# A change to a kernel

A Trainium2 kernel in raw Bass. Each change is traced through the code before it is run; then its result is given, and at the end why.

## The inputs

From the reference program:

~~~python
D_MODEL = 1024
BATCH = 1
SEQ = 512
DEPTH = 1
GRID_W = 64
CTX_LEN = 256
N_DIR = 2
N_MOD = 6
NORM_EPS = 1e-6
RWKV_HEAD = 64
RWKV_HEADS = 8
D_RWKV = RWKV_HEADS * RWKV_HEAD
LORA_W = 64
LORA_A = 64
LORA_G = 128
RWKV_COLS = 3 * D_RWKV + LORA_W + LORA_A + LORA_G
GN_EPS = 64e-5
MLSTM_HEADS = 4
MLSTM_DQK = 64
MLSTM_DV = 128
D_MLSTM_QK = MLSTM_HEADS * MLSTM_DQK
D_MLSTM = MLSTM_HEADS * MLSTM_DV
MLSTM_CHUNK = 64
IN_SIZES = (RWKV_COLS, 2 * D_MLSTM_QK, D_MLSTM, N_DIR * MLSTM_HEADS, N_DIR * MLSTM_HEADS, D_MLSTM, D_MODEL, D_MODEL)
IN_COLS = RWKV_COLS + 2 * D_MLSTM_QK + 2 * D_MLSTM + 2 * N_DIR * MLSTM_HEADS + 2 * D_MODEL
PEER_HEADS = 8
N_KEYS = 128
N_EXPERTS = N_KEYS * N_KEYS
PEER_TOPK = 16
PEER_QDIM = 256
KEY_DIM = PEER_QDIM // 2
PEER_BLOCK = 128
kernel_name = "hybrid_rwkv7_mlstm_peer_dit_layer"
~~~

The reference program's inputs, by name, type and shape:

~~~text
x: float32 [1, 512, 1024]
c: float32 [1, 1024]
ctx: float32 [1, 256, 1024]
c_ctx: float32 [1024]
ada_w: float32 [1, 1024, 6144]
ada_b: float32 [1, 6144]
norm1_g: float32 [1, 1024]
w_in: float32 [1, 1024, 5392]
rwkv_conv: float32 [1, 3, 1792]
rwkv_w0: float32 [1, 2, 512]
rwkv_w_up: float32 [1, 2, 64, 512]
rwkv_a0: float32 [1, 2, 512]
rwkv_a_up: float32 [1, 2, 64, 512]
rwkv_g_up: float32 [1, 128, 512]
rwkv_k_k: float32 [1, 512]
rwkv_k_a: float32 [1, 512]
rwkv_r_k: float32 [1, 512]
rwkv_ln_w: float32 [1, 512]
rwkv_ln_b: float32 [1, 512]
mlstm_conv: float32 [1, 3, 512]
mlstm_i_b: float32 [1, 2, 4]
mlstm_f_b: float32 [1, 2, 4]
mlstm_norm_g: float32 [1, 512]
w_branch_a: float32 [1, 512, 1024]
w_branch_b: float32 [1, 512, 1024]
w_out: float32 [1, 1024, 1024]
norm2_g: float32 [1, 1024]
peer_wq: float32 [1, 1024, 2048]
peer_keys: float32 [1, 8, 2, 128, 128]
peer_u: float32 [1, 16384, 1024]
peer_v: float32 [1, 16384, 1024]
final_g: float32 [1024]
~~~

## The kernel

This version passes the check below. Parts that the changes do not touch are left out, as marked.

~~~python
from contextlib import ExitStack
import numpy as np
import concourse.bass as bass
from concourse import mybir
F32 = mybir.dt.float32
F32R = mybir.dt.float32r
U32 = mybir.dt.uint32
ALU = mybir.AluOpType
ACT = mybir.ActivationFunctionType
AX = mybir.AxisListType
P = 128
D = 1024
KT = D // P
TX, TC = 512, 256
# ... lines 15 to 21 left out
PAIRS = 4
# ... lines 23 to 30 left out
PH, NK, TOPK = 8, 128, 16
class Count:
    def __init__(self, eng, sem):
        self.eng, self.sem, self.n = eng, sem, 0
# ... lines 35 to 40 left out
        self.sem, self.names = sem, list(names)
# ... lines 42 to 53 left out
class Buffers:
# ... lines 55 to 60 left out
    def clear_semaphores(self, nc):
        nc.clear_and_free_semaphores(self.used)
        self.used = []
        nc.all_engine_barrier()
def alloc(nc, ctx, side="left"):
    def sb(name, shape, dt=F32):
        return ctx.enter_context(nc.sbuf_tensor(name, shape, dt, side=side))
# ... lines 68 to 76 left out
def phase_front(nc, a, b, h_dram):
    with ExitStack() as ctx:
        sb = alloc(nc, ctx)
        def sem(name):
            return b.semaphore(nc, name)
        def psum(name, shape):
            return ctx.enter_context(nc.psum_tensor(name, shape, F32))
# ... lines 84 to 105 left out
        sq = flat_v[:, 0:4 * (TX + TC)].rearrange("p (s n t) -> p s n t", s=2, n=2)
# ... lines 107 to 112 left out
        small_in, x_in, h_out, const_in, conv_in = sem("fr_small"), sem("fr_x"), sem("fr_h_out"), sem("fr_const"), sem("fr_conv")
# ... lines 114 to 118 left out
        scaled, h_hi, h_lo, h_done = sem("fr_scaled"), sem("fr_h_hi"), sem("fr_h_lo"), sem("fr_h_done")
# ... lines 120 to 132 left out
        block = ctx.enter_context(nc.Block())
        @block.sync
        def _(sp):
            sp.dma_start(cc[:], a["cc"]).then_inc(small_in, 16)
            sp.dma_start(b.ident[:], a["ident"]).then_inc(small_in, 16)
            sp.dma_start(g1[:], a["norm1_g"]).then_inc(small_in, 16)
            sp.dma_start(bias[:], a["ada_b"]).then_inc(small_in, 16)
# ... lines 140 to 198 left out
        def _(act):
            act.wait_ge(small_in, 64)
# ... lines 201 to 208 left out
            for p in range(pairs):
                if p >= 2:
                    act.wait_ge(sum_mm, p - 1)
                for lo, hi in halves:
                    src = (xc if lo else xx)[:, 2 * p:2 * p + 2]
                    m = act.activation(sq[:, p % 2, :, lo:hi], src, ACT.Square)
# ... lines 215 to 227 left out
            def high(j):
                act.wait_ge(scaled, 2 * j + 2)
# ... lines 230 to 266 left out
        def _(pe):
            pe.wait_ge(silu_done, 1)
            pe.wait_ge(small_in, 64)
# ... lines 270 to 284 left out
            for p in range(pairs):
                pe.wait_ge(paired, p + 1)
                pe.matmul(ps_x[:, 0], b.ones[:], sq[:, p % 2, 0, 0:TX], start=(p == 0), stop=(p == pairs - 1))
                pe.matmul(ps_c[0][:, 0:TC], b.ones[:], sq[:, p % 2, 0, TX:], start=(p == 0),
# ... lines 289 to 325 left out
        def _(v):
            link = Count(v, dve)
            v.wait_ge(small_in, 64)
# ... lines 329 to 334 left out
            for p in range(pairs):
                v.wait_ge(sq_done, p + 1)
                v.tensor_tensor(sq[:, p % 2, 0], sq[:, p % 2, 0], sq[:, p % 2, 1], ALU.add).then_inc(paired, 1)
# ... lines 338 to 355 left out
            def scale_by(k):
                for s, (lo, hi) in enumerate(halves):
                    v.scalar_tensor_tensor(out=h[:, k, TX:] if s else xx[:, k], in0=(xc if s else xx)[:, k, :],
                                           scalar=scale[:, s, k:k + 1],
                                           in1=rs[:, lo:hi], op0=ALU.mult, op1=ALU.mult).then_inc(scaled, 1)
# ... lines 361 to 434 left out
def phase_rwkv_features(nc, a, b, f, T, tag):
    nch = T // C
    with ExitStack() as ctx:
        sb = alloc(nc, ctx)
        def sem(name):
            return b.semaphore(nc, name + tag)
# ... lines 441 to 447 left out
        ps = [ctx.enter_context(nc.psum_tensor(f"ps_rf{k}" + tag, [P, 512], F32)) for k in range(4)]
        ps_n = [ctx.enter_context(nc.psum_tensor(f"ps_rn{k}" + tag, [P, 512], F32)) for k in range(PAIRS)]
# ... lines 450 to 455 left out
        block = ctx.enter_context(nc.Block())
# ... lines 457 to 561 left out
def phase_rwkv_scan(nc, a, b, f, T, tag, need_out):
    nch = T // C
    with ExitStack() as ctx:
        sb = alloc(nc, ctx)
        def sem(name):
            return b.semaphore(nc, name + tag)
# ... lines 568 to 577 left out
        psw = [[ctx.enter_context(nc.psum_tensor(f"ps_rs{g}{k}" + tag, [P, 2, 512], F32)) for k in range(2)]
               for g in range(2)]
        pe_names = ["Q", "K", "T", "V"] + [x + str(s) for s in LEVELS for x in ("X", "Y", "YT")
                                           if x + str(s) != f"Y{LEVELS[-1]}"] + ["R", "U"] + ["O"] * need_out + ["S"]
# ... lines 582 to 596 left out
        block = ctx.enter_context(nc.Block())
# ... lines 598 to 801 left out
        def _(v):
# ... lines 803 to 817 left out
            def body(i, more):
# ... lines 819 to 850 left out
                for g in range(2):
                    pe_s[g].wait(v, i, "S")
# ... lines 853 to 883 left out
def phase_rwkv_output(nc, a, b, h_dram, mg):
    f = b.fX
    with ExitStack() as ctx:
        sb = alloc(nc, ctx)
        def sem(name):
            return b.semaphore(nc, name)
        g_up = sb("g_up", [P, D_RWKV])
        vecs = b.rwo_vecs
        sq = sb("rwo_sq", [P, 2, PAIRS, TX])
        bonus = sb("rwo_bonus", [P, PAIRS, TX])
        gd = sb("rwo_gd", [P, TX])
        ps = [ctx.enter_context(nc.psum_tensor(f"ps_ro{k}", [P, TX], F32)) for k in range(8)]
        vec_in, tanh_done, gd_done = sem("rwo_in"), sem("rwo_tanh"), sem("rwo_gd_done")
        bonus_in, mean_mm, centred, squared = sem("rwo_bonus_in"), sem("rwo_mean"), sem("rwo_centred"), sem("rwo_squared")
        var_mm, rooted, inverse, gate_mm, evac, dve = (
            sem("rwo_var"), sem("rwo_root"), sem("rwo_inverse"), sem("rwo_gate"), sem("rwo_evac"), sem("rwo_dve"))
        h_in, h_hi, h_lo = [sem(f"mg_h_in{k}") for k in range(2)], sem("mg_h_hi"), sem("mg_h_lo")
        block = ctx.enter_context(nc.Block())
# ... lines 902 to 923 left out
        def _(act):
            act.activation(gd[:], f[:, 13, :], ACT.Tanh, scale=0.5).then_inc(tanh_done, 1)
            for n, (z, c) in enumerate(units):
                act.wait_ge(centred, n + 1)
                act.activation(sq[:, z, c], b.rwo[:, z, c], ACT.Square).then_inc(squared, 1)
# ... lines 929 to 934 left out
            for n, (z, c) in enumerate(units):
                act.wait_ge(var_mm, n + 1)
                act.activation(sq[:, z, c], ps[n % 4][:], ACT.Ln, bias=b.eps[:, 1:2], scale=1.0 / C).then_inc(rooted, 1)
            for n, (z, c) in enumerate(units):
                act.wait_ge(rooted, n + 1)
                act.activation(sq[:, z, c], sq[:, z, c], ACT.Exp, scale=-0.5).then_inc(inverse, 1)
# ... lines 941 to 945 left out
        def _(pe):
# ... lines 947 to 950 left out
            for n, (z, c) in enumerate(units):
                pe.wait_ge(squared, n + 1)
                if n < 4:
                    pe.wait_ge(centred, n + 5)
                else:
                    pe.wait_ge(rooted, n - 3)
                pe.matmul(ps[n % 4][:], b.block_ones[:], sq[:, z, c], start=True, stop=True).then_inc(var_mm, 1)
            def o_tile(n):
                pe.wait_ge(mg.w_lo, n + 1)
                pe.wait_ge(rooted, n + 5)
# ... lines 961 to 980 left out
        def _(v):
# ... lines 982 to 996 left out
            for n, (z, c) in enumerate(units):
                v.wait_ge(inverse, n + 1)
                m = v.tensor_tensor(sq[:, z, c], sq[:, z, c], b.rwo[:, z, c], ALU.mult)
            link(m)
            link(v.tensor_tensor(b.ya[:], sq[:, 0], sq[:, 1], ALU.add))
# ... lines 1002 to 1017 left out
def phase_values(nc, a, b):
    T = TX + TC
    NCH = T // MC
    with ExitStack() as ctx:
        sb = alloc(nc, ctx)
        def sem(name):
            return b.semaphore(nc, name)
# ... lines 1025 to 1036 left out
        ps_x = ctx.enter_context(nc.psum_tensor("ps_gx", [P, TX], F32))
        ps_c = ctx.enter_context(nc.psum_tensor("ps_gc", [P, 512], F32))
        ps_v = [ctx.enter_context(nc.psum_tensor(f"ps_pv{k}", [P, 512], F32)) for k in range(2)]
        ps_t = [ctx.enter_context(nc.psum_tensor(f"ps_gt{k}", [P, 512], F32)) for k in range(2)]
        v_in, small_in, next_in = sem("val_in"), sem("mlg_in"), sem("mls_in")
# ... lines 1042 to 1046 left out
        block = ctx.enter_context(nc.Block())
# ... lines 1048 to 1050 left out
        def _(sp):
            sp.dma_start(wv[:], a["w_mv"]).then_inc(v_in, 16)
            sp.dma_start(bias[:], a["gate_bias"]).then_inc(small_in, 16)
            sp.dma_start(resets[:], a["gate_resets"]).then_inc(small_in, 16)
            sp.dma_start(ident[:], a["ident"][0:GROWS, 0:GROWS]).then_inc(small_in, 16)
# ... lines 1056 to 1105 left out
        def _(v):
# ... lines 1107 to 1115 left out
            v.wait_ge(small_in, 48)
# ... lines 1117 to 1166 left out
def phase_mlstm(nc, a, b):
# ... lines 1168 to 1175 left out
    with ExitStack() as ctx:
        sb = alloc(nc, ctx)
        def sem(name):
            return b.semaphore(nc, name)
# ... lines 1180 to 1195 left out
        ps_s = [ctx.enter_context(nc.psum_tensor(f"ps_ms{k}", [P, 512], F32)) for k in range(2)]
        ps_e = [ctx.enter_context(nc.psum_tensor(f"ps_me{k}", [P, 512], F32)) for k in range(2)]
        ps_u = [ctx.enter_context(nc.psum_tensor(f"ps_mu{k}", [P, 512], F32)) for k in range(2)]
        ps_i = [ctx.enter_context(nc.psum_tensor(f"ps_mi{k}", [P, 512], F32)) for k in range(2)]
# ... lines 1200 to 1203 left out
        den_done, sq_done, rooted, dve = sem("ml_den"), sem("ml_sq"), sem("ml_root"), sem("ml_dve")
# ... lines 1205 to 1207 left out
        scaled, summed, turned = sem("ml_scaled"), sem("ml_sum"), sem("ml_turned")
        block = ctx.enter_context(nc.Block())
# ... lines 1210 to 1218 left out
        def _(g):
# ... lines 1220 to 1230 left out
            g.wait_ge(rooted, 2)
            for n in range(n_x):
                g.tensor_tensor(y[:, 1, n].rearrange("p (h v) -> p h v", v=DV), hc[:, 1, n, :, 0:DV],
                                ssq[:, 1, n].unsqueeze(2).to_broadcast([P, MH, DV]), ALU.mult).then_inc(scaled, 1)
        @block.tensor
        def _(pe):
# ... lines 1237 to 1248 left out
            for p in range(2):
                mm = pe.matmul(ps_e[1][p * DQK:(p + 1) * DQK, 0:(n_c + n_x) * per], b.ones[0:GROWS, 0:DQK],
# ... lines 1251 to 1331 left out
            for n in range(n_x):
                pe.wait_ge(summed, n + 1)
# ... lines 1334 to 1338 left out
        def _(act):
# ... lines 1340 to 1379 left out
            act.activation(ssq[:], ssq[:], ACT.Ln, bias=b.eps[:, 0:1], scale=1.0 / DV).then_inc(rooted, 1)
            act.wait_ge(rooted, 1)
            act.activation(ssq[:], ssq[:], ACT.Exp, scale=-0.5).then_inc(rooted, 1)
# ... lines 1383 to 1387 left out
        def _(v):
# ... lines 1389 to 1467 left out
            v.wait_ge(rooted, 2)
            for n in range(n_x):
# ... lines 1470 to 1472 left out
                v.wait_ge(scaled, n + 1)
                v.tensor_tensor(y[:, 0, n], y[:, 0, n], y[:, 1, n], ALU.add).then_inc(summed, 1)
# ... lines 1475 to 1487 left out
def phase_merge(nc, a, b, mg, first):
    with ExitStack() as ctx:
        sb = alloc(nc, ctx)
        def sem(name):
            return b.semaphore(nc, name)
# ... lines 1493 to 1496 left out
        sq = h2 = h
# ... lines 1498 to 1500 left out
        ps = [ctx.enter_context(nc.psum_tensor(f"ps_mg{k}", [P, TX], F32)) for k in range(8)]
# ... lines 1502 to 1507 left out
        x_done = [sem(f"mg_x_done{k}") for k in range(2)]
        squared, sum_mm, rooted, dve, pair = sem("mg_sq"), sem("mg_sum"), sem("mg_root"), sem("mg_dve"), sem("mg_pair")
        added, scaled, h2_hi, h2_lo = sem("mg_added"), sem("mg_scaled"), sem("mg_h2_hi"), sem("mg_h2_lo")
        q_mm, q_out = sem("mg_q_mm"), sem("mg_q_out")
        block = ctx.enter_context(nc.Block())
# ... lines 1513 to 1534 left out
        def _(g):
# ... lines 1536 to 1538 left out
            for j in range(KT - 1):
                n = O_TILES + PART * KT + 2 + j
                mg.rest(g, n % 2, n)
                if j:
                    g.wait_ge(squared, j + 1)
                    if j > 1:
                        g.wait_ge(added, j - 1)
                    g.tensor_tensor(sq[:, 0], sq[:, 0], sq[:, j], ALU.add).then_inc(added, 1)
            mg.rest(g, 1, N_TILES + 1)
        @block.tensor
        def _(pe):
# ... lines 1550 to 1566 left out
            for n in range(KT):
                pe.wait_ge(w_lo, out_tile(0, n) + 1)
                if n >= 2:
                    pe.wait_ge(x_done[n % 2], n // 2 + 1)
# ... lines 1571 to 1576 left out
            pe.wait_ge(added, KT - 2)
            pe.matmul(ps[1][:], b.ones[:], sq[:, 0, :], start=True, stop=False)
            pe.wait_ge(squared, KT)
            mm = pe.matmul(ps[1][:], b.ones[:], sq[:, KT - 1, :], start=False, stop=True)
# ... lines 1581 to 1589 left out
        def _(act):
# ... lines 1591 to 1604 left out
            def square(j):
                act.wait_ge(x_done[j % 2], j // 2 + 2)
                act.activation(sq[:, j], b.x1[:, j], ACT.Square).then_inc(squared, 1)
# ... lines 1608 to 1616 left out
            act.activation(rs[:], ps[1][:], ACT.Ln, bias=b.eps[:, 0:1], scale=1.0 / D).then_inc(rooted, 1)
            act.wait_ge(rooted, 1)
            act.activation(rs[:], rs[:], ACT.Exp, scale=-0.5).then_inc(rooted, 1)
            for j in range(KT):
                act.wait_ge(scaled, j + 1)
# ... lines 1622 to 1626 left out
        def _(v):
            link = Count(v, dve)
            for k in range(2):
                v.sem_inc(m_used[k], 1)
                v.sem_inc(x_done[k], 1)
# ... lines 1632 to 1659 left out
            with v.Fori(0, half) as i:
                for k in range(2):
                    v.wait_ge(w_mm, out_tile(i, k) + 1)
                    tile = bass.ds(i * 2 + k, 1)
                    v.scalar_tensor_tensor(out=b.x1[:, tile, :], in0=ps[4 * k][:].unsqueeze(1),
                                           scalar=gt[:, tile], in1=b.x1[:, tile, :],
                                           op0=ALU.mult, op1=ALU.add).then_inc(x_done[k], 1)
            for k in range(2):
                v.wait_ge(x_done[k], half + 1)
# ... lines 1669 to 1671 left out
            v.wait_ge(rooted, 2)
# ... lines 1673 to 1676 left out
            for j in range(KT):
                v.scalar_tensor_tensor(out=h2[:, j], in0=b.x1[:, j], scalar=g2[:, j:j + 1], in1=rs[:],
                                       op0=ALU.mult, op1=ALU.mult).then_inc(scaled, 1)
# ... lines 1680 to 1684 left out
class Hidden:
    AHEAD = 4
    def __init__(self, nc, ctx, a, b, a_dram):
# ... lines 1688 to 1692 left out
        self.ps = [ctx.enter_context(nc.psum_tensor(f"ps_a{k}", [P, TX], F32)) for k in range(2)]
        self.raw_in = [nc.alloc_semaphore(f"hd_raw_in{k}") for k in range(2)]
        self.stored = [nc.alloc_semaphore(f"hd_stored{k}") for k in range(2)]
        self.w_stored = [nc.alloc_semaphore(f"w_stored{k}") for k in range(2)]
        self.hi, self.lo, self.mm, self.out = (nc.alloc_semaphore(f"hd_{n}") for n in ("hi", "lo", "mm", "out"))
    def load(self, sp, t, q, first=False):
# ... lines 1699 to 1715 left out
    def gelu(self, act, t, q):
        act.wait_ge(self.mm, t * 4 + (q + 1))
        act.wait_ge(self.stored[q % 2], t * 32 + (q // 2 + 1) * 16)
        act.activation(self.act[:, q % 2], self.ps[q % 2][:], ACT.Gelu).then_inc(self.out, 1)
    def store(self, sp, t, q):
        sp.wait_ge(self.out, t * 4 + (q + 3))
        sp.dma_start(self.dram[t * 4 + q], self.act[:, q % 2]).then_inc(self.stored[q % 2], 16)
# ... lines 1723 to 1725 left out
def phase_route(nc, a, b, hidden, first):
    with ExitStack() as ctx:
        sb = alloc(nc, ctx)
        def sem(name):
            return b.semaphore(nc, name)
# ... lines 1731 to 1733 left out
        S = b.acc[:, 4:8].rearrange("p (h k) (t n) -> p h k t n", h=2, n=NK)
# ... lines 1735 to 1746 left out
        iota = sb("iota16", [P, TOPK])
        src = sb("slot_src", [P, 2, TT, PH, TOPK])
        SC = sb("SC", [P, TT, PH, TOPK])
        weight = sb("slot_weight", [P, TT, PH * TOPK])
        total = sb("soft_total", [P, TT * PH])
        ps_q = [ctx.enter_context(nc.psum_tensor(f"ps_q{k}", [P, TX], F32)) for k in range(2)]
        ps_s = [ctx.enter_context(nc.psum_tensor(f"ps_sc{k}", [P, TT, NK], F32)) for k in range(2)]
        keys_in, ring_in, iota_in = first.keys_in, first.ring_in, sem("rt_iota")
        w_hi = [sem(f"rt_w_hi{k}") for k in range(2)]
        w_lo = [sem(f"rt_w_lo{k}") for k in range(2)]
        q_mm = [sem(f"rt_q_mm{k}") for k in range(2)]
        q_out = [sem(f"rt_q_out{k}") for k in range(2)]
        s_mm = [sem(f"rt_s_mm{k}") for k in range(2)]
        s_out = [sem(f"rt_s_out{k}") for k in range(2)]
        s_free = [sem(f"rt_s_free{k}") for k in range(2)]
        groups = (("max1",), ("ix1", "left"), ("max2",), ("ix2", "cand"), ("cmax1",), ("cix1", "cleft"), ("cmax2",),
                  ("cix2",), ("pos",), ("posf",), ("eq",))
        dve_s = Steps(sem("rt_dve"), [f"{x}{hh}" for names in groups for hh in range(2) for x in names]
                      + ["pick1", "sum1", "sum0", "out0", "out1"])
        pool_s = Steps(sem("rt_pool"), ["pick0"])
        turn, turn_g = sem("rt_turn"), sem("rt_turn_pool")
        sub_done, exp_done, soft, weight_done, turned, slots_out = (
            sem(f"sl_{n}") for n in ("sub", "exp", "dve", "weight", "turned", "out"))
        block = ctx.enter_context(nc.Block())
        score_rows = SC[:].rearrange("p t h k -> p (t h) k")
        weight_rows = weight[:].rearrange("p t (h k) -> p (t h) k", k=TOPK)
        @block.sync
        def _(sp):
            def ring_load(h, k):
                sp.wait_ge(w_lo[k], h)
                sp.dma_start(ring[:, k], a["w_q"][h * 2 + k]).then_inc(ring_in[k], 16)
            for k in range(2):
# ... lines 1779 to 1789 stand in the diff
                    hidden.store(sp, i, q)
                    hidden.next_load(sp, i, q)
            for t in range(PH // 2, ROUTE_T):
                for q in range(4):
                    hidden.store(sp, t, q)
                    hidden.next_load(sp, t, q)
        def indices(eng, hh):
            for side in range(2):
                m = eng.tensor_tensor(pick[:, hh, side], pick[:, hh, side], ix_f[:, hh, side].unsqueeze(2)
                                      .to_broadcast([P, TT, TOPK, TOPK]), ALU.mult)
            return m
        @block.gpsimd
        def _(g):
            def rest(h, k):
                g.wait_ge(w_hi[k], h + 1)
                g.tensor_tensor(wl[:, k], ring[:, k], wh[:, k], ALU.subtract).then_inc(w_lo[k], 1)
            def choices(i):
                dve_s.wait(g, i, "eq0")
                g.sem_inc(turn_g, 1)
                pool_s.mark(indices(g, 0))
            pool_s.start(g)
            for k in range(2):
                g.sem_inc(w_lo[k], 1)
            for k in range(2):
                rest(1, k)
            for q in range(4):
                hidden.rest(g, 0, q)
            for i in range(PH // 2):
                for h in (2 * i + 1, 2 * i + 2):
                    for k in range(2):
                        if 1 < h < PH:
                            rest(h, k)
# ... lines 1822 to 1827 left out
            choices(PH // 2 - 1)
# ... lines 1829 to 1831 left out
        def _(pe):
# ... lines 1833 to 1860 left out
            with pe.Fori(1, PH // 2) as i:
                heads(i)
            for n in range(2 * PH, 4 * ROUTE_T - 2):
                hidden.multiply(pe, n // 4, n % 4)
            dve_s.wait(pe, PH // 2 - 1, "out1")
            for side in range(2):
                pe.wait_ge(q_out[side], PH + 1)
# ... lines 1868 to 1874 left out
            pe.wait_ge(s_out[0], PH + 1)
# ... lines 1876 to 1879 left out
        def _(act):
# ... lines 1881 to 1891 left out
            for i in range(PH // 2):
                for hh in range(2):
                    h = 2 * i + hh
                    for k in range(2):
# ... lines 1896 to 1899 left out
                        if h + 1 < PH:
                            split(h + 1, k)
                    act.wait_ge(s_free[hh], i + 1)
                    for k in range(2):
                        act.wait_ge(s_mm[k], h + 1)
                        act.activation(S[:, hh, k], ps_s[k][:], ACT.Copy).then_inc(s_out[k], 1)
# ... lines 1906 to 1911 left out
            for n in range(4 * (PH // 2), 4 * ROUTE_T):
# ... lines 1913 to 1918 left out
        def _(v):
# ... lines 1920 to 1927 left out
            with v.Fori(0, PH // 2) as i:
                for hh in range(2):
# ... lines 1930 to 1932 left out
                    for t, p in both:
                        m = v.max(top[:, hh, t, p, 0:8], S[:, hh, p, t, :])
                    dve_s.mark(m)
                for hh in range(2):
                    when(i, f"max1{hh}")
                    for t, p in both:
                        m = v.max_index(ix[:, hh, t, p, 0:8], top[:, hh, t, p, 0:8], S[:, hh, p, t, :])
                    dve_s.mark(m)
                    for t, p in both:
                        m = v.match_replace(left[:, hh, t, p], top[:, hh, t, p, 0:8], S[:, hh, p, t, :], LOW)
# ... lines 1943 to 1998 left out
                    dve_s.mark(m)
                dve_s.wait(v, i, "eq1")
                dve_s.mark(indices(v, 1))
                for hh in (1, 0):
                    if hh:
                        dve_s.wait(v, i, "pick1")
                    else:
                        pool_s.wait(v, i, "pick0")
                    v.sem_inc(turn, 1)
                    for side in range(2):
                        m = v.tensor_reduce(picked[:, hh, side], pick[:, hh, side].rearrange("p t k m -> p (t k) m"),
                                            AX.X, ALU.add)
                    dve_s.mark(m)
                for hh in range(2):
                    dve_s.wait(v, i, f"sum{hh}")
                    dve_s.mark(v.tensor_copy(src[:, :, :, bass.ds(i * 2 + hh, 1), :].rearrange(
                        "p s t o k -> p s t (o k)"), picked[:, hh].rearrange("p s (t k) -> p s t k", k=TOPK)))
            dve_s.wait(v, PH // 2 - 1, "out1")
            v.tensor_tensor(weight_rows, score_rows, score_rows[:, :, 0:1].to_broadcast([P, TT * PH, TOPK]),
                            ALU.subtract).then_inc(sub_done, 1)
            v.memset(b.slots[:, :, TX:], 0.0).then_inc(slots_out, 1)
            link = Count(v, soft)
            v.wait_ge(exp_done, 1)
            link(v.tensor_reduce(total[:], weight_rows, AX.X, ALU.add))
            link(v.reciprocal(total[:], total[:]))
            v.tensor_tensor(weight_rows, weight_rows, total[:].unsqueeze(2).to_broadcast([P, TT * PH, TOPK]),
                            ALU.mult).then_inc(weight_done, 1)
            for k in range(3):
                v.wait_ge(turned, k + 1)
                bank = ps_q[k][:] if k < 2 else ps_s[0][:].rearrange("p t n -> p (t n)")
                v.tensor_copy(b.slots[:, k, 0:TX], bank).then_inc(slots_out, 1)
                if k != 1:
# ... lines 2031 to 2037 stand in the diff
    BODY = TURNS * S * SUB
    LOOPS = W_TOKENS // BODY
    with ExitStack() as ctx:
        sb = alloc(nc, ctx)
        def sem(name):
            return b.semaphore(nc, name)
        oi = b.acc[:, 0:S].rearrange("p s (k n) -> p s k n", n=NK)
        oj = b.acc[:, S:2 * S].rearrange("p s (k n) -> p s k n", n=NK)
        iota = sb("iota128", [P, NK])[:]
        away = sb("w_away", [P, S, NK])
        cur = sb("w_token", [P, S, 2])
        wb = sb("w_block", [P, 2, NK, W_TOKENS])
        ps = [ctx.enter_context(nc.psum_tensor(f"ps_w{k}", [P, SUB, NK], F32)) for k in range(S)]
        small_in = sem("w_in")
        built, built_a, mm, evac = ([sem(f"w_{n}{k}") for k in range(S)] for n in ("built", "built_act", "mm", "evac"))
# ... lines 2053 to 2059 stand in the diff
            with eng.Fori(0, n_outer) as o:
                for half in range(2):
                    with eng.Fori(0, LOOPS) as g:
                        body(o * (2 * BODY * LOOPS) + g * BODY + half * (BODY * LOOPS),
                             o * (2 * LOOPS) + g + half * LOOPS, half, g, o)
                    if after is not None:
                        after(o, half)
        def subs(step):
            return [((2 * step + k) % S, (2 * step + k) // S, (2 * step + k) * SUB) for k in range(2)]
        @block.sync
        def _(sp):
            sp.dma_start(iota, a["iota"]).then_inc(small_in, 16)
            for half in range(2):
                sp.sem_inc(stored[half], 16)
            def body(t0, n, half, g, o):
                for q in range(steps):
                    hidden.store(sp, n + ROUTE_T, q)
                    hidden.next_load(sp, n + ROUTE_T, q)
            def after(o, half):
                for s in range(S):
                    sp.wait_ge(evac[s], o * (2 * LOOPS * TURNS) + ((half + 1) * (LOOPS * TURNS) + 1))
                sp.dma_start(w_dram[o * 2 + half], wb[:, half]).then_inc(stored[half], 16)
            bodies(sp, body, after)
        @block.vector
        def _(v):
            v.wait_ge(small_in, 16)
            def body(t0, n, half, g, o):
                for q in range(steps):
                    for s, r, dt in subs(q):
                        v.wait_ge(mm[s], n * TURNS + (r + 1))
                        for k in range(SUB - 2):
                            v.tensor_scalar(oi[:, s, k], iota, b.slots[:, 0, bass.ds(t0 + (dt + k), 1)],
                                            b.slots[:, 2, bass.ds(t0 + (dt + k), 1)], ALU.is_equal, ALU.mult)
                        v.tensor_tensor(oj[:, s], iota.unsqueeze(1).to_broadcast([P, SUB, NK]),
                                        b.slots[:, 1, bass.ds(t0 + dt, SUB)].unsqueeze(2).to_broadcast([P, SUB, NK]),
                                        ALU.is_equal).then_inc(built[s], 1)
                    hidden.rest(v, n + (ROUTE_T + 1), q)
            bodies(v, body)
        @block.gpsimd
        def _(g_):
            g_.wait_ge(small_in, 16)
            g_.sem_inc(built_p, S)
            def body(t0, n, half, g, o):
                for q in range(steps):
                    for s, r, dt in subs(q):
                        g_.wait_ge(built_p, n * (TURNS * S) + (r * S + s + 1))
                        g_.sem_inc(turn, 1)
                        g_.tensor_copy(cur[:, s], b.slots[:, 0:3:2, bass.ds(t0 + (dt + SUB - 1), 1)].rearrange(
                            "p k o -> p (k o)")).then_inc(fetched, 1)
                        g_.wait_ge(fetched, n * (TURNS * S) + (r * S + s + 1))
                        g_.wait_ge(mm[s], n * TURNS + (r + 1))
                        g_.sem_inc(turn, 1)
                        g_.tensor_scalar(oi[:, s, SUB - 1], iota, cur[:, s, 0:1], cur[:, s, 1:2],
                                         ALU.is_equal, ALU.mult).then_inc(built_p, 1)
            bodies(g_, body)
        @block.tensor
        def _(pe):
            for s in range(S):
                pe.sem_inc(mm[s], 1)
            def body(t0, n, half, g, o):
                for q in range(steps):
                    hidden.multiply(pe, n + ROUTE_T, q)
                    for s, r, dt in subs(q):
                        pe.wait_ge(built[s], n * TURNS + (r + 1))
                        pe.wait_ge(built_a[s], n * TURNS + (r + 1))
                        pe.wait_ge(built_p, n * (TURNS * S) + (r * S + s + S + 1))
                        pe.wait_ge(evac[s], n * TURNS + (r + 1))
                        for k in range(SUB):
                            m = pe.matmul(ps[s][:, k, :], oi[:, s, k], oj[:, s, k], start=True, stop=True)
                        m.then_inc(mm[s], 1)
            bodies(pe, body)
        @block.scalar
        def _(act):
            def measure(t, s):
                act.activation(away[:, s], iota, ACT.Abs, bias=b.slots[:, 3, bass.ds(t, 1)]).then_inc(dist, 1)
            def build(t, s, turn_):
                act.wait_ge(dist, turn_ * S + (s + 1))
                act.activation(oi[:, s, SUB - 2], away[:, s], ACT.Relu, bias=b.slots[:, 2, bass.ds(t, 1)],
                               scale=b.slots[:, 4, bass.ds(t, 1)]).then_inc(built_a[s], 1)
            act.wait_ge(small_in, 16)
            for s in range(S):
                act.sem_inc(evac[s], 1)
                measure(s * SUB + (SUB - 2), s)
                build(s * SUB + (SUB - 2), s, 0)
            def body(t0, n, half, g, o):
                for q in range(steps):
                    hidden.gelu(act, n + ROUTE_T, q)
                    hidden.split(act, n + (ROUTE_T + 1), q)
                    for s, r, dt in subs(q):
                        t_next = t0 + (S * SUB + dt + SUB - 2)
                        measure(t_next, s)
                        act.wait_ge(mm[s], n * TURNS + (r + 2))
                        act.wait_ge(stored[half], o * 16 + 16)
                        act.activation(wb[:, half, :, bass.ds(g * BODY + dt, SUB)].rearrange("p j t -> p t j"),
# ... lines 2154 to 2160 stand in the diff
    with ExitStack() as ctx:
        sb = alloc(nc, ctx)
        def sem(name):
            return b.semaphore(nc, name)
        v_raw = sb("v_raw", [P, G, D])
        vh, vl = sb("v_hi", [P, G, D], F32R), sb("v_lo", [P, G, D], F32R)
        wr = sb("w_ring", [P, 2, W_BLOCKS, 2, W_TOKENS])
        ga = sb("gated", [P, G, TX])
        gh, gl = sb("gated_hi", [P, G, TX], F32R), sb("gated_lo", [P, G, TX], F32R)
        fg = sb("final_g", [P, KT])
        rs = sb("fin_rs", [P, TX])
        sq = v_raw[:].rearrange("p g (h t) -> p (g h) t", t=TX)
        ps_y = [ctx.enter_context(nc.psum_tensor(f"ps_y{k}", [P, TX], F32)) for k in range(KT - 2)] + hidden.ps
# ... lines 2174 to 2182 stand in the diff
            def load_w(r, p):
                if not isinstance(r, int) or r:
                    sp.wait_ge(gated, r * G + (2 * p - 2))
                sp.dma_start(wr[:, p], w_src[:, :, bass.ds(r * G + 2 * p, 2), :]).then_inc(w_in[p], 16)
            def load_va(r, q):
                if not isinstance(r, int) or r:
                    sp.wait_ge(v_lo, r * G + (q - G + 1))
                sp.dma_start(v_raw[:, q], a["v"][r * G + q]).then_inc(v_in[q], 16)
                if not isinstance(r, int) or r:
                    sp.wait_ge(g_lo, r * G + (q - G + 1))
                else:
                    sp.wait_ge(hidden.stored[q % 2], (q // 2 + 2) * 16)
                sp.dma_start(ga[:, q], hidden.dram[r * G + q]).then_inc(a_in[q], 16)
            sp.dma_start(fg[:], a["final_g"]).then_inc(small_in, 16)
            for half in range(2):
                sp.wait_ge(hidden.w_stored[half], 16 * (W_BLOCKS // 2 + 1))
            for q in range(G):
                if q % 2 == 0:
                    load_w(0, q // 2)
                load_va(0, q)
            with sp.Fori(0, rounds - first_t - 2) as i:
                for q in range(G):
                    hidden.store(sp, i + first_t, q)
                    hidden.next_load(sp, i + first_t, q)
            for q in range(G):
                hidden.store(sp, rounds - 2, q)
                if q < 2:
                    hidden.next_load(sp, rounds - 2, q)
            for q in range(G):
                hidden.store(sp, rounds - 1, q)
            for k in range(2):
                sp.wait_ge(hidden.stored[k], NK // 2 * 16 + 16)
# ... lines 2215 to 2219 left out
            for j in range(KT):
                sp.wait_ge(scaled, j + 1)
                sp.dma_start(out[:, j, :], b.acc[:, j]).then_inc(stored, 16)
            sp.wait_ge(stored, 16 * KT)
        @block.scalar
        def _(act):
            act.sem_inc(y_mm, G)
            def split_v(r, q):
                act.wait_ge(v_in[q], r * 16 + 16)
                act.wait_ge(y_mm, r * G + (q + 1))
                act.activation(vh[:, q], v_raw[:, q], ACT.Copy).then_inc(v_hi, 1)
            def split_g(r, q):
                act.wait_ge(gated, r * G + (q + 1))
                act.activation(gh[:, q], ga[:, q], ACT.Copy).then_inc(g_hi, 1)
            with act.Fori(0, rounds - first_t - 1) as i:
                for q in range(G):
                    hidden.gelu(act, i + first_t, q)
                    hidden.split(act, i + (first_t + 1), q)
            for q in range(G):
                split_v(0, q)
                split_g(0, q)
                hidden.gelu(act, rounds - 1, q)
            with act.Fori(1, rounds) as i:
                for q in range(G):
                    split_v(i, q)
                    split_g(i, q)
            for j in range(KT):
                act.wait_ge(x_done, j + 1)
                act.activation(sq[:, j], b.x1[:, j], ACT.Square).then_inc(squared, 1)
            act.wait_ge(summed, 1)
            act.activation(rs[:], ps_y[0][:], ACT.Ln, bias=b.eps[:, 0:1], scale=1.0 / D).then_inc(rooted, 1)
            act.wait_ge(rooted, 1)
            act.activation(rs[:], rs[:], ACT.Exp, scale=-0.5).then_inc(rooted, 1)
        @block.gpsimd
        def _(g):
# ... lines 2255 to 2260 stand in the diff
                for q in range(G):
                    if q % 2 == 0:
                        v.wait_ge(w_in[q // 2], i * 16 + 16)
                    v.wait_ge(a_in[q], i * 16 + 16)
                    t = ga[:, q].rearrange("p (n t) -> p n t", t=W_TOKENS)
                    v.tensor_tensor(t, t, wr[:, q // 2, :, q % 2, :], ALU.mult).then_inc(gated, 1)
                    v.wait_ge(v_hi, i * G + (q + 1))
                    v.tensor_tensor(vl[:, q], v_raw[:, q], vh[:, q], ALU.subtract).then_inc(v_lo, 1)
                    v.wait_ge(g_hi, i * G + (q + 1))
                    v.tensor_tensor(gl[:, q], ga[:, q], gh[:, q], ALU.subtract).then_inc(g_lo, 1)
            for j in range(KT):
                v.wait_ge(y_done, j + 1)
                v.scalar_tensor_tensor(out=b.x1[:, j], in0=ps_y[j][:], scalar=b.mod[:, 5 * KT + j, 0:1],
                                       in1=b.x1[:, j], op0=ALU.mult, op1=ALU.add).then_inc(x_done, 1)
            v.wait_ge(small_in, 16)
            v.wait_ge(rooted, 2)
            for j in range(KT):
                v.scalar_tensor_tensor(out=b.acc[:, j], in0=b.x1[:, j], scalar=fg[:, j:j + 1], in1=rs[:],
                                       op0=ALU.mult, op1=ALU.mult).then_inc(scaled, 1)
        @block.tensor
        def _(pe):
            with pe.Fori(0, rounds - first_t) as i:
                for q in range(G):
                    hidden.multiply(pe, i + first_t, q)
            def output(m, q, first, last):
                w = slice(m * P, (m + 1) * P)
                return product(pe, ps_y[m][:], vh[:, q, w], vl[:, q, w], gh[:, q], gl[:, q], first, last)
            def ready(r, q):
                pe.wait_ge(v_lo, r * G + (q + 1))
                pe.wait_ge(g_lo, r * G + (q + 1))
            for q in range(G):
                ready(0, q)
                for m in range(KT):
                    if q == 0 and m >= KT - 2:
                        pe.wait_ge(hidden.out, NK + m - (KT - 2) + 1)
                    mm = output(m, q, q == 0, False)
                mm.then_inc(y_mm, 1)
            with pe.Fori(1, rounds - 1) as i:
                for q in range(G):
                    ready(i, q)
                    for m in range(KT):
                        mm = output(m, q, False, False)
                    mm.then_inc(y_mm, 1)
            for q in range(G):
                ready(rounds - 1, q)
            for m in range(KT):
# ... lines 2307 to 2315 stand in the diff
        sb = alloc(nc, ctx)
        b = Buffers()
        b.ones = sb("ones", [P, P])
        b.eps = sb("eps", [P, 4])
        b.ident = sb("ident", [P, P])
        b.mod = sb("mod", [P, N_MOD * KT, 2])
        b.silu_c = sb("silu_c", [P, KT, 2])
        b.acc = sb("mixed", [P, KT, TX])
        b.ya, b.yb = b.acc[:, 0:PAIRS], b.acc[:, PAIRS:]
        mixers = ExitStack()
        b.masks = alloc(nc, mixers)("rwkv_masks", [P, 2, N_MASKS, C])
        b.unit = alloc(nc, mixers)("unit", [P, C])
        b.block_ones = alloc(nc, mixers)("block_ones", [P, P])
        const = ctx.enter_context(nc.semaphore("const_done"))
        with nc.Block() as block:
            @block.gpsimd
            def _(g):
                g.memset(b.ones[:], 1.0).then_inc(const, 1)
                g.memset(b.eps[:, 0:1], NORM_EPS).then_inc(const, 1)
                g.memset(b.eps[:, 1:2], GN_EPS).then_inc(const, 1)
                g.memset(b.eps[:, 2:3], -HALF_DECAY).then_inc(const, 1)
                g.wait_ge(const, 4)
        h_dram = nc.dram_tensor("h_scratch", [P, KT, TX], F32, kind="Internal").ap()
        with mixers:
            sm = alloc(nc, mixers)
            b.fX = sm("fX", [P, RW_TILES, TX])
            spent = ExitStack()
            b.fC = alloc(nc, spent, "right")("fC", [P, RW_TILES, TC])
            b.wa_up = sm("wa_up", [P, 2, D_RWKV])
            b.rw_vecs = sm("rw_vecs", [P, 6, PAIRS])
            b.rwo_vecs = sm("rwo_vecs", [P, 3, PAIRS])
            with ExitStack() as ml:
                sl = alloc(nc, ml)
# ... lines 2349 to 2354 left out
                with ExitStack() as norm:
                    b.h = alloc(nc, norm)("h_f32", [P, KT, TX + TC])
                    b.w_gates = alloc(nc, norm)("win_gates", [P, KT, F_ROW + GROWS])
                    with ExitStack() as parts:
# ... lines 2359 to 2364 left out
                    b.mlstm_g = later("mlstm_g", [P, MH])
                    b.win_v = later("win_v", [P, KT, MH * DV])
                    phase_values(nc, a, b)
                    phase_mlstm(nc, a, b)
            b.clear_semaphores(nc)
            with ExitStack() as rw:
                sr, gone = alloc(nc, rw), alloc(nc, spent, "right")
                b.ke = sr("ke", [P, 2, PAIRS, TX])
                b.kk = gone("kk", [P, PAIRS, TX])
                b.qa = gone("qa", [P, 2, PAIRS, TX])
                b.G = gone("G", [P, 2, PAIRS, TX // C * (C + 1)])
                b.state = gone("rw_state", [P, 2, PAIRS, C])
                phase_rwkv_features(nc, a, b, b.fC, TC, "_c")
                phase_rwkv_scan(nc, a, b, b.fC, TC, "_c", False)
                phase_rwkv_features(nc, a, b, b.fX, TX, "_x")
                b.rwo = sr("rwo", [P, 2, PAIRS, TX])
                phase_rwkv_scan(nc, a, b, b.fX, TX, "_x", True)
                spent.close()
                b.clear_semaphores(nc)
                late = alloc(nc, ctx, "right")
                b.h2h = late("h2_hi", [P, KT, TX], F32R)
                b.h2l = late("h2_lo", [P, KT, TX], F32R)
                merging = ExitStack()
                mg = MergeWeights(nc, merging, a, b)
                phase_rwkv_output(nc, a, b, h_dram, mg)
        w_dram = nc.dram_tensor("w_scratch", [W_BLOCKS, P, NK, W_TOKENS], F32, kind="Internal").ap()
        a_dram = nc.dram_tensor("a_scratch", [NK, P, TX], F32, kind="Internal").ap()
        b.x1 = sb("x1", [P, KT, TX])
        first = FirstQuery(nc, ctx, b)
        with merging:
            phase_merge(nc, a, b, mg, first)
        hidden = Hidden(nc, ctx, a, b, a_dram)
        with ExitStack() as route:
# ... lines 2398 to 2406 stand in the diff
    k, n = w.shape
    return w.reshape(k // P, P, n // P, P).transpose(2, 1, 0, 3)
def turned(x):
    return x.T.reshape(-1, P, x.shape[0]).transpose(1, 0, 2)
def laid_out(x, c, ctx, c_ctx, ada_w, ada_b, norm1_g, w_in, rwkv_conv, rwkv_w0, rwkv_w_up, rwkv_a0,
             rwkv_a_up, rwkv_g_up, rwkv_k_k, rwkv_k_a, rwkv_r_k, rwkv_ln_w, rwkv_ln_b, mlstm_conv,
             mlstm_i_b, mlstm_f_b, mlstm_norm_g, w_branch_a, w_branch_b, w_out, norm2_g, peer_wq,
             peer_keys, peer_u, peer_v, final_g):
    rw_cols = RW_TILES * P
    ends = np.cumsum([rw_cols, 2 * MH * DQK, MH * DV, 2 * MH, 2 * MH, MH * DV, D, D])
    w_rw, w_qk, w_mv, w_i, w_f, w_o, w_ga, w_gb = np.split(w_in[0], ends[:-1], axis=1)
    gates = np.zeros((D, F_ROW + GROWS), w_in.dtype)
    gate_bias = np.zeros((GROWS, 2), w_in.dtype)
    for k, (w, bias) in enumerate(((w_i, mlstm_i_b[0]), (w_f, mlstm_f_b[0]))):
        for z in range(2):
            gates[:, F_ROW * k + 32 * z:F_ROW * k + 32 * z + MH] = w[:, z * MH:(z + 1) * MH]
            gate_bias[32 * z:32 * z + MH, k] = bias[z]
    w_ab = np.concatenate([w_branch_a[0], w_branch_b[0]], 0)
    merge = np.stack([weight_tiles(w_ga), weight_tiles(w_gb), weight_tiles(w_ab)], 1)
    merge = np.concatenate([weight_tiles(w_o), merge.reshape(3 * KT, P, KT, P), weight_tiles(w_out[0])])
    r = np.arange(P)
    mask = np.zeros((P, 2, MC), np.float32)
    mask[:, 0] = np.where(r[:, None] <= r[None, :], 0.0, NEG)
    mask[:, 1] = np.where(r[:, None] >= r[None, :], 0.0, NEG)
    resets = np.zeros((GROWS, 2, (TX + TC) // MC, MC), np.float32)
    resets[:, 0, :, 1:] = 1.0
    resets[:, 1, :, 0] = NEG
    select = np.zeros((GROWS, UNITS, P), np.float32)
    for u in range(UNITS):
        select[u % MH + 32 * (u // MH), u] = 1.0
    return {
        "xT": turned(x[0]), "ctxT": turned(ctx[0]),
        "cc": np.stack([c[0], c_ctx], -1).reshape(KT, P, 2).transpose(1, 0, 2),
# ... lines 2440 to 2455 left out
        "keys": peer_keys[0].transpose(3, 0, 1, 2).reshape(P, 2 * PH, NK),
# ... lines 2457 to 2460 left out
        "block_ones": np.kron(np.eye(2, dtype=np.float32), np.ones((C, C), np.float32)),
# ... lines 2462 to 2477 left out
~~~

## The check

Each version is built for the chip and then run in the instruction-level simulator with its race detector on. The run must end, and the outputs must be finite and agree with the reference within bounds. A version can fail by a data race, a semaphore race, a deadlock, NaN or inf, wrong values, a read of memory that it has not written, or a refusal by the build. The simulator fills memory that was never written with NaN and refuses most reads of bytes that still belong to an earlier tile.

## Change 1, to the kernel above

~~~diff
--- before.py
+++ after.py
@@ -1779,11 +1779,13 @@
                 sp.sem_inc(hidden.stored[k], 16)
                 hidden.load(sp, 0, k, first=True)
             sp.dma_start(iota[:], a["iota"][:, 0:TOPK]).then_inc(iota_in, 16)
+            for k in range(2):
+                ring_load(2, k)
             for q in range(2, 6):
                 hidden.load(sp, q // 4, q % 4)
             for i in range(PH // 2):
                 for h in (2 * i + 1, 2 * i + 2):
-                    if 1 < h < PH:
+                    if 2 < h < PH:
                         for k in range(2):
                             ring_load(h, k)
                 for q in range(4):
@@ -2031,7 +2033,7 @@
                     v.tensor_scalar(b.slots[:, 3 + k // 2, 0:TX], bank, -1.0, None, ALU.mult).then_inc(slots_out, 1)
 W_TOKENS = 64
 W_BLOCKS = TX // W_TOKENS
-def phase_weights(nc, a, b, hidden, w_dram):
+def phase_weights(nc, a, b, hidden, w_dram, block):
     SUB = 4
     S = 4
     TURNS = 2
@@ -2053,7 +2055,6 @@
         dist = sem("w_dist")
         built_p, fetched, turn = sem("w_built_pool"), sem("w_fetched"), sem("w_turn")
         stored = hidden.w_stored
-        block = ctx.enter_context(nc.Block())
         n_outer = W_BLOCKS // 2
         steps = TURNS * S // 2
         def bodies(eng, body, after=None):
@@ -2154,7 +2155,7 @@
                                        ps[s][:], ACT.Copy).then_inc(evac[s], 1)
                         build(t_next, s, n * TURNS + (r + 1))
             bodies(act, body)
-def phase_experts(nc, a, b, hidden, w_dram, out):
+def phase_experts(nc, a, b, hidden, w_dram, out, block):
     G = 4
     rounds = NK // G
     first_t = ROUTE_T + WEIGHT_T
@@ -2174,9 +2175,8 @@
         v_in, a_in = ([sem(f"ex_{n}{k}") for k in range(G)] for n in ("v_in", "a_in"))
         w_in = [sem(f"ex_w_in{k}") for k in range(2)]
         v_hi, v_lo, gated, g_hi, g_lo, y_mm = (sem(f"ex_{n}") for n in ("v_hi", "v_lo", "gated", "g_hi", "g_lo", "y_mm"))
-        small_in, y_done, x_done, squared, summed, rooted, scaled, stored = (
-            sem(f"fin_{n}") for n in ("in", "y", "x", "sq", "sum", "root", "scaled", "stored"))
-        block = ctx.enter_context(nc.Block())
+        small_in, y_done, x_done, squared, added, summed, rooted, scaled, stored = (
+            sem(f"fin_{n}") for n in ("in", "y", "x", "sq", "added", "sum", "root", "scaled", "stored"))
         w_src = w_dram.rearrange("n i j t -> i n j t")
         @block.sync
         def _(sp):
@@ -2255,6 +2255,11 @@
             with g.Fori(0, rounds - first_t - 1) as i:
                 for q in range(G):
                     hidden.rest(g, i + (first_t + 1), q)
+            for j in range(1, KT - 1):
+                g.wait_ge(squared, j + 1)
+                if j > 1:
+                    g.wait_ge(added, j - 1)
+                g.tensor_tensor(sq[:, 0], sq[:, 0], sq[:, j], ALU.add).then_inc(added, 1)
         @block.vector
         def _(v):
             with v.Fori(0, rounds) as i:
@@ -2307,9 +2312,10 @@
                 for q in range(G):
                     mm = output(m, q, False, q == G - 1)
                 mm.then_inc(y_done, 1)
-            for j in range(KT):
-                pe.wait_ge(squared, j + 1)
-                mm = pe.matmul(ps_y[0][:], b.ones[:], sq[:, j], start=(j == 0), stop=(j == KT - 1))
+            pe.wait_ge(added, KT - 2)
+            pe.matmul(ps_y[0][:], b.ones[:], sq[:, 0], start=True, stop=False)
+            pe.wait_ge(squared, KT)
+            mm = pe.matmul(ps_y[0][:], b.ones[:], sq[:, KT - 1], start=False, stop=True)
             mm.then_inc(summed, 1)
 def build_program(nc, a, out):
     with ExitStack() as ctx:
@@ -2398,9 +2404,12 @@
             st = alloc(nc, route)
             b.slots = st("slots", [P, 5, TX + 16])
             phase_route(nc, a, b, hidden, first)
-            phase_weights(nc, a, b, hidden, w_dram)
-        b.clear_semaphores(nc)
-        phase_experts(nc, a, b, hidden, w_dram, out)
+            b.clear_semaphores(nc)
+            joined = ExitStack()
+            block = joined.enter_context(nc.Block())
+            phase_weights(nc, a, b, hidden, w_dram, block)
+        with joined:
+            phase_experts(nc, a, b, hidden, w_dram, out, block)
 def column(v):
     return v.reshape(-1, P).T
 def weight_tiles(w):
~~~

### Trace

1. The hunks in order.
 - Sync in `phase_route`: `ring_load(2, k)` moves ahead of the `hidden.load` calls 2 to 5, and the loop starts at head 3. It touches `ring`, `ring_in`, `w_lo`.
 - `phase_weights` takes `block` and no longer opens its own `nc.Block()`.
 - `phase_experts` does the same, and gains the semaphore `added`.
 - GpSimd in experts sums `sq[:, 1..6]` into `sq[:, 0]`.
 - PE replaces eight matmuls into `ps_y[0]` by two.
 - In `build_program`, `clear_semaphores` moves before `phase_weights`. One `joined` block spans both phases, while the `route` stack (`slots`) and the weights stack still close between them.

2. Ring load. Does it wait for something that now sits behind it on the sync queue?
 - `ring_load(2, k)` waits `w_lo[k] >= 2`. GpSimd gives 1 by `sem_inc` and 1 by `rest(1, k)`, which waits `w_hi[k] >= 2`, that is, ACT's `split(1, k)`.
 - GpSimd runs `rest(1, k)` before every `hidden.rest(g, 0, q)`.
 - ACT's lines before its head loop, and the body of `Hidden.load`, are left out. With two `raw_in` semaphores and `first=True` for loads 0 and 1 only, load 2 appears to wait for a release that follows `rest(1, k)`; then `split(1, k)` could not have needed load 2 before either.
 - The wait value and the overwritten slot are those of the old head-2 load. Heads 3 to 7 remain in the loop, so each head is still loaded once. No fault is shown here.

3. The new sum. `sq` is `v_raw` viewed as 8 rows of 512.
 - First trip j=1: `squared >= 2`, so rows 0 and 1 are written. Middle trip j=4: `squared >= 5`, `added >= 3`. Last j=6: `squared >= 7`, `added >= 5`; afterwards `added` is 6.
 - PE waits `KT - 2 = 6`, reads row 0, then waits `squared >= 8` and reads row 7. Rows 0 to 6 are in row 0, so all eight count once.
 - `ps_y[0]` is rewritten after `squared >= 7` by way of `added`; square j follows `x_done >= j+1`, so the vector read of `ps_y[0]` is over. Two matmuls, start then stop, form one group.
 - GpSimd touches SBUF only. `added` is allocated in the same tuple, nine names for nine strings. The suspicion closes at `pe.wait_ge(added, KT - 2)`.

4. Semaphore clearing. The clear now follows the route block's end and precedes the weights semaphores, with `all_engine_barrier` in the helper. Weights and experts semaphores are then live together with distinct prefixes. `hidden`'s come from `nc.alloc_semaphore`, outside `b.semaphore`. Nothing is cleared under a live wait in the printed lines.

5. The removed block boundary. Does experts storage overlap storage that weights still uses? Bytes per partition from the base of `slots`:
 - Weights: `slots` 5·528·4 = 10560, at 0 to 10560, with row 2 at 4224 to 6336 and row 4 at 8448 to 10560; `iota128` to 11072; `w_away` to 13120; `w_token` to 13152; `w_block` to 78688.
 - Experts on the same left side, after both stacks close: `v_raw` 0 to 16384, `v_hi` to 32768, `v_lo` to 49152, `w_ring` to 57344, `gated` to 65536, `gated_hi` to 73728, `gated_lo` to 81920, `final_g` after that.
 - So `v_raw` lies over `slots`, `iota128`, `w_away`, `w_token` and the start of `w_block`. `final_g` lies beyond `w_block`, so its early DMA meets nothing of weights.

6. What does sync wait for before `v_raw`? `sp.wait_ge(hidden.w_stored[half], 16 * (W_BLOCKS // 2 + 1))` is 80: 16 from `sem_inc` plus four stores of 16 each. Both halves of `wb` have therefore left for DRAM before `load_w` and `load_va`. Each store waited for all four `evac[s]`. For the last, o=3, half=1, LOOPS = 64/32... here BODY = 2·4·4 = 32 and W_TOKENS = 64, so LOOPS = 2; the wait is 3·8 + (2·4 + 1) = 33 per s, which is 1 plus 32 turns over n = 0..15. So every evacuation is covered.

7. Do the other engines finish their weights accesses before that? Vector's and GpSimd's last builds read `slots` and `iota` ahead of the last matmuls, which wait `built` and `built_p`; `evac` follows `mm`. They are ordered. PE's `ps_y` writes come after `v_lo`, hence after sync's loads, hence after the reads of the `ps_w` banks.

8. ACT runs one turn ahead. In its body the order is `measure(t_next, s)`, the copy with `.then_inc(evac[s], 1)`, then `build(t_next, s, ...)`. Last trip: n=15, q=3, s=3, r=1, t0=480, dt=28, so t_next = 480 + 16 + 28 + 2 = 526, inside the 528 columns. After the final `evac[3]` increment ACT still issues `build(526, 3, 32)`: it reads `away[:, 3]` (12608 to 13120), `slots[:, 2, 526]` (6328) and `slots[:, 4, 526]` (10552). It increments `built_a[3]`, which nothing waits for any more.

9. Could another wait on sync order that build before the loads?
 - `load_va(0, q)` skips the `v_lo` wait for r=0 and issues `sp.dma_start(v_raw[:, q], ...)` straight after the `w_stored` wait (with `load_w(0, ...)` between).
 - The only other wait is `hidden.stored[q % 2] >= (q // 2 + 2) * 16`, 32 or 48, counts for early hidden tiles, long reached.
 - ACT's next increments of `hidden.out`, from gelu in experts, do follow the build, but sync waits for them only in `hidden.store`, after all four `load_va` calls.
 - Thus `v_raw[:, 1]` (4096 to 8192) covers byte 6328, `v_raw[:, 2]` (8192 to 12288) covers 10552, and `v_raw[:, 3]` (12288 to 16384) covers `away[3]`. The DMA writes and the ACT reads have no path between them. The Trainium skill's overview says engines run in parallel and synchronise only through semaphores. Formerly the block end separated them.

10. Weighing. The ring load, sum and clear hold on the printed lines. The trailing ACT build against the `v_raw` loads is unordered on every schedule, although by timing the store's delay would usually let the build finish first, so values would likely stay right. The race detector is expected to report it before any value goes wrong. The left-out lines could hardly add a sync wait on `built_a`. The forecast is a data race.

Verdict before the run: it fails with a data race (chance of passing: 12 in 100).

### Result

The version failed with a semaphore race.

~~~text
SemaphoreRace: Pool (I-11222) increments semaphore 156:hd_lo from 96 to 97 and is not ordered after SP (I-11920)'s wait for it >= 96, which can be met by DVE (I-9382) (incremented it to 96) and also by this update: on hardware the wait may pass after either.
~~~

## Trying a fix

Pool's increment of `hd_lo` to 97 is ordered neither after SP's wait for 96 nor after DVE's increment to 96. `phase_weights` has Vector call `hidden.rest`, and `phase_experts` has GpSimd call it, so one count changes engines there. The shared `block` removed the boundary that had put DVE's 96 before Pool's first increment. A repair must order Pool behind that 96; a Pool wait on `hidden.lo` before its loop covers every later Pool increment. The bodies of `rest` and `load` are left out, so 96 is taken from the message. A separate race, which steps 8 and 9 found, has the same origin: `build(526, 3, 32)` against the `v_raw` loads. SP must wait for `built_a[3]`: 1 + 4·2·2·2 = 33.

~~~diff
--- before.py
+++ after.py
@@ -2082,4 +2082,5 @@
                 sp.dma_start(w_dram[o * 2 + half], wb[:, half]).then_inc(stored[half], 16)
             bodies(sp, body, after)
+            sp.wait_ge(built_a[S - 1], n_outer * 2 * LOOPS * TURNS + 1)
         @block.vector
         def _(v):
@@ -2253,4 +2254,5 @@
         @block.gpsimd
         def _(g):
+            g.wait_ge(hidden.lo, 96)
             with g.Fori(0, rounds - first_t - 1) as i:
                 for q in range(G):
~~~

Pool's first experts increment now follows DVE's 96, which needs nothing from Pool's experts code, so the wait can end. SP's new wait follows its last weights store and needs only ACT's last build; no later increment of `built_a[3]` exists. No space is added. The risks are another access across the joined phases in left-out `Hidden` lines and a fault in the new sum, which the run had not reached. A pass is expected. Chance of passing: 83 in 100.

The patched version passed the check.

The pass shows that with both waits no reported race remains; no run tested either wait alone, and no chip ran the patched version. The patch cures the fault and keeps the joined block, but Pool gives up overlap with DVE's last rests, and the `final_g` load now also waits for `built_a[3]`. "A repair must order Pool behind that 96" is too strict: order after SP's wait, or one engine for all rests, would also do. "SP must wait for `built_a[3]`" is too strict as well: any other order of ACT's last build before the `v_raw` loads, or `v_raw` placed off the bytes it reads, would do.

## Why change 1 failed

For a wait for at least a count, an increment that it did not count is safe when it is ordered after the wait or after the increments that were counted; the message reports one that is ordered after neither. Before the change, the end of the weights block and the barrier in `b.clear_semaphores(nc)` gave that order.

A chip can pass the wait early too, as the message says; the Trainium skill's DMA page describes the same miscount for a semaphore shared by two in-flight DMAs. The likely harm is that SP reuses storage DVE still needs (not run, and the body of `load`, where SP's wait would stand, is left out).

The trace in hindsight. Step 7 stopped short. It rightly ordered "Vector's and GpSimd's last builds" through `built`, `built_p` and `evac`, but it looked at no other work of these two engines. DVE's `hidden.rest(v, n + (ROUTE_T + 1), q)` comes after those builds, and none of those semaphores covers it. Step 4 noted that `hidden`'s semaphores live outside the clear, but did not ask which engines increment them. Two printed lines, `hidden.rest(v, ...)` in weights and `hidden.rest(g, ...)` in experts, were enough to raise the question.

The arithmetic in steps 6, 8 and 9 recounts correctly. The fault named there, ACT's trailing `build` against the `v_raw` loads, is likely real, though no message reports it; the patched version orders it with a wait on `built_a`. Step 10 ranked that race first, and so forecast the wrong kind of failure, without having examined the semaphores that both phases share.

To carry over. When two phases are joined into one block, list each semaphore that both phases increment, and for each wait on it check that every increment it does not count is ordered after the wait, or after the increments that it counts. Do this as well as checking the reused memory.
